# A deeper expert-weight buffer ring paid for with a smaller DMA scratch area

A Trainium2 kernel in Tile, reviewed for correctness before it was run.

## The reference

~~~python
import jax, jax.numpy as jnp
from jax import lax
import numpy as np
D_MODEL = 2048
BATCH = 1
SEQ = 256
DEPTH = 1
POOL_WINDOWS = (2, 4, 8, 16)
N_POOL_GROUPS = len(POOL_WINDOWS)
POOL_WIDTH = D_MODEL // 2
POOL_GROUP = POOL_WIDTH // N_POOL_GROUPS
HEAD_DIM = 128
ATTN_WIDTH = D_MODEL // 2
ATTN_HEADS = ATTN_WIDTH // HEAD_DIM
MOBA_BLOCK = 256
MOBA_TOPK = 3
Q_CHUNK = 64
IN_PROJ_WIDTH = POOL_WIDTH + 3 * ATTN_WIDTH + 2 * D_MODEL
N_GROUPS = 4
EXPERTS_PER_GROUP = 4
N_EXPERTS = N_GROUPS * EXPERTS_PER_GROUP
EXPERT_TOPK = 2
D_EXPERT = D_MODEL // 2
RMS_EPS = 1e-6
NEG_INF = -1e30
kernel_name = "hybrid_pool_moba_hmoe_block"
def rms_norm(x, g):
    xf = x.astype(jnp.float32)
    y = xf * lax.rsqrt(jnp.mean(xf * xf, axis=-1, keepdims=True) + RMS_EPS)
    return (y * g.astype(jnp.float32)).astype(x.dtype)
def alibi_slopes(n_heads):
    return jnp.exp2(-8.0 * jnp.arange(1, n_heads + 1, dtype=jnp.float32) / n_heads)
def pool_mixer(u, w_pool, pool_scale):
    B, S, _ = u.shape
    ug = u.reshape(B, S, N_POOL_GROUPS, POOL_GROUP).astype(jnp.float32)
    cs = jnp.cumsum(ug, axis=1)
    t = jnp.arange(S)
    pooled = []
    for gi, w in enumerate(POOL_WINDOWS):
        c = cs[:, :, gi]
        c_prev = jnp.pad(c, ((0, 0), (w, 0), (0, 0)))[:, :S]
        cnt = jnp.minimum(t + 1, w).astype(jnp.float32)[None, :, None]
        pooled.append((c - c_prev) / cnt)
    pooled = jnp.stack(pooled, axis=2)
    mixed = (pooled - ug).astype(u.dtype)
    y = jnp.einsum('bsgc,gcd->bsgd', mixed, w_pool).reshape(B, S, POOL_WIDTH)
    return y * pool_scale
def moba_attention(q, k, v):
    B, S, H, Dh = q.shape
    s_pad = -(-S // MOBA_BLOCK) * MOBA_BLOCK
    pad = ((0, 0), (0, 0), (0, s_pad - S), (0, 0))
    qh = jnp.pad(q.transpose(0, 2, 1, 3), pad)
    kh = jnp.pad(k.transpose(0, 2, 1, 3), pad)
    vh = jnp.pad(v.transpose(0, 2, 1, 3), pad)
    nb = s_pad // MOBA_BLOCK
    topk = min(MOBA_TOPK, nb)
    kb = kh.reshape(B, H, nb, MOBA_BLOCK, Dh)
    vb = vh.reshape(B, H, nb, MOBA_BLOCK, Dh)
    kmean = jnp.mean(kb.astype(jnp.float32), axis=3)
    slopes = alibi_slopes(H)
    scale = HEAD_DIM ** -0.5
    nq = s_pad // Q_CHUNK
    qc = qh.reshape(B, H, nq, Q_CHUNK, Dh).transpose(2, 0, 1, 3, 4)
    b_ar = jnp.arange(B)[:, None, None, None]
    h_ar = jnp.arange(H)[None, :, None, None]
    blk_pos = jnp.arange(MOBA_BLOCK)
    def chunk(args):
        qi, ci = args
        t = ci * Q_CHUNK + jnp.arange(Q_CHUNK)
        own = (ci * Q_CHUNK) // MOBA_BLOCK
        gate = jnp.einsum('bhqd,bhnd->bhqn', qi.astype(jnp.float32), kmean)
        gate = jnp.where(jnp.arange(nb) < own, gate, NEG_INF)
        _, idx = lax.top_k(gate, topk)
        valid = idx < own
        kg = kb[b_ar, h_ar, idx]
        vg = vb[b_ar, h_ar, idx]
        s_sel = jnp.einsum('bhqd,bhqkcd->bhqkc', qi, kg).astype(jnp.float32) * scale
        pos_sel = idx[..., None] * MOBA_BLOCK + blk_pos
        dist_sel = (t[None, None, :, None, None] - pos_sel).astype(jnp.float32)
        s_sel = jnp.where(valid[..., None], s_sel - slopes[None, :, None, None, None] * dist_sel, NEG_INF)
        ko = lax.dynamic_index_in_dim(kb, own, axis=2, keepdims=False)
        vo = lax.dynamic_index_in_dim(vb, own, axis=2, keepdims=False)
        s_own = jnp.einsum('bhqd,bhcd->bhqc', qi, ko).astype(jnp.float32) * scale
        pos_own = own * MOBA_BLOCK + blk_pos
        dist_own = (t[:, None] - pos_own[None, :]).astype(jnp.float32)
        s_own = jnp.where((dist_own >= 0)[None, None], s_own - slopes[None, :, None, None] * dist_own[None, None], NEG_INF)
        scores = jnp.concatenate([s_sel.reshape(B, H, Q_CHUNK, topk * MOBA_BLOCK), s_own], axis=-1)
        p = jax.nn.softmax(scores, axis=-1).astype(v.dtype)
        p_sel = p[..., :topk * MOBA_BLOCK].reshape(B, H, Q_CHUNK, topk, MOBA_BLOCK)
        p_own = p[..., topk * MOBA_BLOCK:]
        return (jnp.einsum('bhqkc,bhqkcd->bhqd', p_sel, vg)
                + jnp.einsum('bhqc,bhcd->bhqd', p_own, vo))
    outs = lax.map(chunk, (qc, jnp.arange(nq, dtype=jnp.int32)))
    out = outs.transpose(1, 0, 3, 2, 4).reshape(B, s_pad, H * Dh)
    return out[:, :S]
def hier_moe(h, w_r_group, b_r_group, w_r_expert, b_r_expert, w_gate, w_up, w_down):
    hf = h.astype(jnp.float32)
    g_logits = hf @ w_r_group.astype(jnp.float32) + b_r_group.astype(jnp.float32)
    g_prob = jax.nn.softmax(g_logits, axis=-1)
    g_w, g_idx = lax.top_k(g_prob, 1)
    e_logits = jnp.einsum('bsd,gde->bsge', hf, w_r_expert.astype(jnp.float32)) + b_r_expert.astype(jnp.float32)
    e_logits = jnp.take_along_axis(e_logits, g_idx[..., None], axis=2)[:, :, 0]
    top_v, top_i = lax.top_k(e_logits, EXPERT_TOPK)
    top_w = jax.nn.softmax(top_v, axis=-1) * g_w
    flat_i = g_idx * EXPERTS_PER_GROUP + top_i
    combine = jnp.sum(jax.nn.one_hot(flat_i, N_EXPERTS, dtype=jnp.float32) * top_w[..., None], axis=-2)
    a = jnp.einsum('bsd,edf->bsef', h, w_gate)
    u = jnp.einsum('bsd,edf->bsef', h, w_up)
    hid = jax.nn.silu(a) * u * combine[..., None].astype(h.dtype)
    return jnp.einsum('bsef,efd->bsd', hid, w_down)
def setup_inputs(seed: int = 0) -> dict:
    key = jax.random.key(seed)
    ks = jax.random.split(key, 18)
    f32 = jnp.float32
    L = DEPTH
    def nrm(k, shape, scale):
        return jax.random.normal(k, shape, f32) * scale
    return {
        "x": nrm(ks[0], (BATCH, SEQ, D_MODEL), 1.0),
        "norm_mix": 1.0 + nrm(ks[1], (L, D_MODEL), 0.02),
        "w_in": nrm(ks[2], (L, D_MODEL, IN_PROJ_WIDTH), D_MODEL ** -0.5),
        "w_pool": nrm(ks[3], (L, N_POOL_GROUPS, POOL_GROUP, POOL_GROUP), POOL_GROUP ** -0.5),
        "pool_scale": 1.0 + nrm(ks[4], (L, POOL_WIDTH), 0.02),
        "w_branch_pool": nrm(ks[5], (L, POOL_WIDTH, D_MODEL), POOL_WIDTH ** -0.5),
        "w_branch_attn": nrm(ks[6], (L, ATTN_WIDTH, D_MODEL), ATTN_WIDTH ** -0.5),
        "w_out": nrm(ks[7], (L, D_MODEL, D_MODEL), D_MODEL ** -0.5),
        "norm_ffn": 1.0 + nrm(ks[8], (L, D_MODEL), 0.02),
        "w_r_group": nrm(ks[9], (L, D_MODEL, N_GROUPS), D_MODEL ** -0.5),
        "b_r_group": nrm(ks[10], (L, N_GROUPS), 0.01),
        "w_r_expert": nrm(ks[11], (L, N_GROUPS, D_MODEL, EXPERTS_PER_GROUP), D_MODEL ** -0.5),
        "b_r_expert": nrm(ks[12], (L, N_GROUPS, EXPERTS_PER_GROUP), 0.01),
        "w_gate": nrm(ks[13], (L, N_EXPERTS, D_MODEL, D_EXPERT), D_MODEL ** -0.5),
        "w_up": nrm(ks[14], (L, N_EXPERTS, D_MODEL, D_EXPERT), D_MODEL ** -0.5),
        "w_down": nrm(ks[15], (L, N_EXPERTS, D_EXPERT, D_MODEL), D_EXPERT ** -0.5),
        "norm_final": 1.0 + nrm(ks[16], (D_MODEL,), 0.02),
    }
def reference(x, norm_mix, w_in, w_pool, pool_scale, w_branch_pool, w_branch_attn, w_out,
              norm_ffn, w_r_group, b_r_group, w_r_expert, b_r_expert, w_gate, w_up, w_down,
              norm_final):
    B, S, _ = x.shape
    splits = [POOL_WIDTH, POOL_WIDTH + ATTN_WIDTH, POOL_WIDTH + 2 * ATTN_WIDTH,
              POOL_WIDTH + 3 * ATTN_WIDTH, POOL_WIDTH + 3 * ATTN_WIDTH + D_MODEL]
    for l in range(DEPTH):
        h = rms_norm(x, norm_mix[l])
        proj = h @ w_in[l]
        u_pool, q, k, v, gl_pool, gl_attn = jnp.split(proj, splits, axis=-1)
        y_pool = pool_mixer(u_pool, w_pool[l], pool_scale[l]) @ w_branch_pool[l]
        qh = q.reshape(B, S, ATTN_HEADS, HEAD_DIM)
        kh = k.reshape(B, S, ATTN_HEADS, HEAD_DIM)
        vh = v.reshape(B, S, ATTN_HEADS, HEAD_DIM)
        y_attn = moba_attention(qh, kh, vh) @ w_branch_attn[l]
        merged = jax.nn.sigmoid(gl_pool) * y_pool + jax.nn.sigmoid(gl_attn) * y_attn
        x = x + merged @ w_out[l]
        h = rms_norm(x, norm_ffn[l])
        x = x + hier_moe(h, w_r_group[l], b_r_group[l], w_r_expert[l], b_r_expert[l],
                         w_gate[l], w_up[l], w_down[l])
    return rms_norm(x, norm_final)
_drawn_inputs = setup_inputs
def setup_inputs(seed=0):
    import zlib
    import numpy as np
    out = dict(_drawn_inputs(seed))
    spreads = {}
    factors = {'norm_mix': 4.903,
     'pool_scale': 2.81,
     'norm_ffn': 7.661,
     'b_r_group': 27.344,
     'b_r_expert': 22.725,
     'norm_final': 24.525}
    for name, (base, spread) in spreads.items():
        noise = np.random.default_rng([zlib.crc32(name.encode()), seed]).standard_normal(out[name].shape)
        drawn = base * np.exp(spread * noise) if base else spread * noise
        out[name] = __import__('jax').numpy.asarray(drawn.astype(out[name].dtype))
    for name, factor in factors.items():
        out[name] = (out[name] * factor).astype(out[name].dtype)
    return out
~~~

## The kernel before

This version passed the check below.

~~~python
import math
from contextlib import ExitStack
import numpy as np
import concourse.bass as bass
import concourse.tile as tile
from concourse import mybir
from concourse._compat import with_exitstack
from concourse.bass import ds
F32 = mybir.dt.float32
F32R = mybir.dt.float32r
I32 = mybir.dt.int32
U32 = mybir.dt.uint32
BF16 = mybir.dt.bfloat16
AF = mybir.ActivationFunctionType
ALU = mybir.AluOpType
AX = mybir.AxisListType
PSUM = bass.MemoryType.PSUM
P = 128
D = 2048
S = 256
NT = S // P
KD = D // P
PW = 1024
HD = 128
NH = 8
NE = 16
NG = 4
DE = 1024
WINDOWS = (2, 4, 8, 16)
EPS = 1e-6
CAP = 64
NP = NE // 2
BIG = 1e30
KC = 4
CH = KC * 512
NRAW, NXW, NLW = 2, 5, 2
RW = 32
NBUSY = 40
NWARM = 18
@with_exitstack
def block_kernel(ctx, tc, A):
    nc = tc.nc
    out = A["out"]
    pe, act, dve, pool, sp = nc.tensor, nc.scalar, nc.vector, nc.gpsimd, nc.sync
    const = ctx.enter_context(tc.tile_pool(name="const", bufs=1))
    acc = const.tile([P, NT, D], F32, name="acc")
    ident = const.tile([P, P], F32, name="ident")
    tri = const.tile([P, 2, P], BF16, name="tri")
    iota = const.tile([P, CAP + 1], F32, name="iota")
    sel4 = const.tile([P, RW], F32, name="sel4")
    gmix = const.tile([P, KD], F32, name="gmix")
    gffn = const.tile([P, KD], F32, name="gffn")
    pscale = const.tile([P, 8], F32, name="pscale")
    br = const.tile([P, RW], F32, name="br")
    st = const.tile([P, 64], F32, name="st")
    halfc = const.tile([P, 2], F32, name="halfc")
    posm = const.tile([P, NT, NE], F32, name="posm")
    W = const.tile([P, NT, NE], F32, name="W")
    ovf = const.tile([P, 1], I32, name="ovf")
    gfin = const.tile([KD, P], F32, name="gfin")
    wraw = ctx.enter_context(tc.tile_pool(name="wraw", bufs=NRAW))
    ps = ctx.enter_context(tc.tile_pool(name="ps", bufs=2, space=PSUM))
    def pmm(shape=(P, 512), **k):
        return ps.tile(list(shape), F32, name="mm", bufs=4, **k)
    def ptp(shape=(P, 512)):
        return ps.tile(list(shape), F32, name="tp", bufs=2)
    def psc(shape=(P, 512)):
        return ps.tile(list(shape), F32, name="sc", bufs=2)
    act.dma_start(out=gmix, in_=A["norm_mix"])
    pool.memset(halfc, -0.5)
    def sum_eps(ssq, v):
        dve.tensor_reduce(v, ssq, AX.X, ALU.add)
        dve.tensor_scalar(v, v, 1.0 / D, EPS, ALU.mult, ALU.add)
    def rms(part, v0, rstd, k):
        v, y, z = (st[:, c + k:c + k + 1] for c in (40, 42, 44))
        pool.tensor_scalar(v, part, 1.0 / D, v0, ALU.mult, ALU.add)
        pool.tensor_tensor(y, v, halfc[:, 0:1], ALU.pow)
        pool.tensor_tensor(z, y, y, ALU.mult)
        pool.tensor_tensor(z, z, v, ALU.mult)
        pool.tensor_scalar(z, z, -0.5, 1.5, ALU.mult, ALU.add)
        pool.tensor_tensor(rstd, y, z, ALU.mult)
    d16 = [ctx.enter_context(tc.tile_pool(name=f"d16{i}", bufs=1, side="right")) for i in range(2)]
    dense = ctx.enter_context(ExitStack())
    dw, dn = (dense.enter_context(tc.tile_pool(name=n, bufs=2, side="right")) for n in ("dw", "dn"))
    astack = ExitStack()
    atp = astack.enter_context(tc.tile_pool(name="atp", bufs=2, side="right"))
    xstack = ExitStack()
    xp = xstack.enter_context(tc.tile_pool(name="xp", bufs=1))
    xp.tile([P, 24], F32, name="shift")
    xh = xp.tile([P, KD, S], F32R, name="xh")
    xl = xp.tile([P, KD, S], F32R, name="xl")
    dist = atp.tile([P, 384], F32, name="dist", bufs=1)
    warm = atp.tile([P, 256], BF16, name="warm", bufs=1)
    dve.memset(warm, 1.0)
    wps = psc((P, 256))
    for _ in range(NWARM):
        pe.matmul(wps, warm[:, 0:P], warm, start=True, stop=True)
    wr = dn.tile([P, KD, RW], F32, name="wr", bufs=1)
    def home(i, name, dtype, shape):
        return d16[i].tile(list(shape), dtype, name=name, tag="home", bufs=1)
    acts = [home(i, f"act{i}", F32, (P, 2, D)) for i in range(2)]
    def act8(i, a, b):
        return acts[i // 2][:, i % 2, 0:a * b].rearrange("p (a b) -> p a b", b=b)
    def t2(name, shape=(P, 512), dtype=F32):
        return dn.tile(list(shape), dtype, name=name, tag="t2", bufs=4)
    def split_raw(src, raw, parts, also=None):
        n = CH // parts
        for i in range(parts):
            c = slice(i * n, (i + 1) * n)
            sp.dma_start(out=raw[:, c], in_=src[:, c])
        res = []
        for h in range(2):
            wh = dw.tile([P, CH // 2], F32R, name="wh", bufs=2)
            wl = dw.tile([P, CH // 2], F32R, name="wl", bufs=2)
            m = min(n, CH // 2)
            for i in range(CH // 2 // m):
                c = slice(i * m, (i + 1) * m)
                o = slice(h * CH // 2 + i * m, h * CH // 2 + (i + 1) * m)
                act.copy(wh[:, c], raw[:, o])
                if also is not None:
                    also(2 * h + i)
                dve.tensor_tensor(wl[:, c], raw[:, o], wh[:, c].bitcast(F32), ALU.subtract)
            res.append((wh.rearrange("p (k n) -> p k n", n=512), wl.rearrange("p (k n) -> p k n", n=512)))
        return res
    def project(src, nchunk, stat, before=None, loaded=None, parts=1, after=None, also=None):
        res = [pmm() for _ in range(NT)]
        K = nchunk * KC
        for c in range(nchunk):
            if before is not None:
                before(c)
            if c % 2 == 0:
                raw = wraw.tile([P, 2 * CH], F32, name="raw")
            halves = split_raw(src[c], raw[:, c % 2 * CH:(c % 2 + 1) * CH], parts, also if c == 0 else None)
            if loaded is not None:
                loaded(c)
            def high(ki, t):
                k = c * KC + ki
                w = halves[ki // 2][0][:, ki % 2]
                pe.matmul(res[t], stat(0, k, t), w, start=(k == 0), stop=False)
                pe.matmul(res[t], stat(1, k, t), w, start=False, stop=False)
            def low(ki, t):
                k = c * KC + ki
                pe.matmul(res[t], stat(0, k, t), halves[ki // 2][1][:, ki % 2], start=False, stop=(k == K - 1))
            if after is not None and c == nchunk - 1:
                for t in range(NT):
                    for h in range(2):
                        for f in (high, low):
                            for ki in range(2):
                                f(2 * h + ki, t)
                    after(res, t)
            else:
                for h in range(2):
                    for f in (high, low):
                        for ki in range(2):
                            for t in range(NT):
                                f(2 * h + ki, t)
        return res
    rstd = st[:, 2:4]
    xt = [act8(1 + i, 8, S) for i in range(2)]
    def turned(k):
        return xt[k // 8][:, k % 8]
    def load_xt(c, eng, cuts):
        i = 0
        for j in cuts:
            eng.dma_start(out=xt[c // 2][:, 4 * c % 8 + i:4 * c % 8 + j], in_=A["x_t"][c, :, i:j])
            i = j
    def split_x(c, ks=range(4)):
        for k in (4 * c + i for i in ks):
            act.activation(xh[:, k], turned(k), AF.Copy, scale=gmix[:, k:k + 1])
            dve.scalar_tensor_tensor(xl[:, k], turned(k), gmix[:, k:k + 1], xh[:, k].bitcast(F32),
                                     op0=ALU.mult, op1=ALU.subtract)
    def x_first(c):
        if c == 0:
            load_xt(0, act, (1, 2, 4))
    def x_next(c):
        if c + 1 < 4:
            load_xt(c + 1, sp, (4,))
            split_x(c + 1)
    def rows(c):
        if c < NT:
            sp.dma_start(out=acc[:, c], in_=A["x"][c])
    def row_norm():
        for t in range(NT):
            for c in range(4):
                junk = t2("junk")
                act.activation(junk, acc[:, t, c * 512:(c + 1) * 512], AF.Square,
                               accum_out=st[:, 8 + 4 * t + c:9 + 4 * t + c])
            sum_eps(st[:, 8 + 4 * t:11 + 4 * t], st[:, 48 + t:49 + t])
            rms(st[:, 11 + 4 * t:12 + 4 * t], st[:, 48 + t:49 + t], rstd[:, t:t + 1], t)
    def xstat(part, k, t):
        return (xl if part else xh)[:, k, t * P:(t + 1) * P]
    win = A["w_in"]
    def in_block(nb, **kw):
        return project([win[nb, c] for c in range(4)], 4, xstat, **kw)
    band = act8(3, 4, 384)
    u = act8(0, NT, PW)
    r0 = in_block(0, before=x_first, loaded=x_next, parts=4, also=lambda i: split_x(0, (i,)))
    r1 = in_block(1, loaded=rows)
    row_norm()
    for b, r in enumerate((r0, r1)):
        for t in range(NT):
            act.activation(u[:, t, b * 512:(b + 1) * 512], r[t], AF.Copy, scale=rstd[:, t:t + 1])
    wpool = act8(1, 8, 256)
    def tables(c):
        if c == 0:
            sp.dma_start(out=ident, in_=A["c_ident"])
            sp.dma_start(out=pscale, in_=A["pool_scale"])
            sp.dma_start(out=wpool, in_=A["w_pool"].rearrange("p g k n -> p (g k) n"))
            sp.dma_start(out=band, in_=A["c_band"])
        if c == 2:
            sp.dma_start(out=dist, in_=A["c_dist"])
            sp.dma_start(out=iota, in_=A["c_iota"])
            trif = t2("trif", (P, 2, P))
            sp.dma_start(out=trif, in_=A["c_tri"])
            pool.tensor_copy(tri, trif)
            sp.dma_start(out=sel4, in_=A["c_sel"])
            sp.dma_start(out=gffn, in_=A["norm_ffn"])
            sp.dma_start(out=gfin, in_=A["norm_final"])
            sp.dma_start(out=wr, in_=A["w_r"])
            sp.dma_start(out=br, in_=A["b_r"].partition_broadcast(P))
    yph = xp.tile([P, 8, S], F32R, name="yph")
    ypl = xp.tile([P, 8, S], F32R, name="ypl")
    def pooled(g):
        mx = t2("mx", (P, 2, S))
        for j in range(2):
            c = 2 * g + j
            pm = psc((P, S))
            pe.matmul(pm, u[:, 0, c * P:(c + 1) * P], band[:, g, 0:256], start=True, stop=False)
            pe.matmul(pm[:, P:S], u[:, 1, c * P:(c + 1) * P], band[:, g, 256:384], start=False, stop=True)
            act.copy(mx[:, j], pm)
        for j in range(2):
            c = 2 * g + j
            pm = psc((P, S))
            for kk in range(2):
                pe.matmul(pm, wpool[:, 2 * g + kk, j * P:(j + 1) * P], mx[:, kk], start=(kk == 0), stop=(kk == 1))
            act.activation(yph[:, c], pm, AF.Copy, scale=pscale[:, c:c + 1])
            dve.scalar_tensor_tensor(ypl[:, c], pm, pscale[:, c:c + 1], yph[:, c].bitcast(F32),
                                     op0=ALU.mult, op1=ALU.subtract)
    kT = act8(2, NH, S)
    v = act8(3, NT, PW)
    for dst, b0 in ((kT, 4), (None, 2)):
        for b in range(2):
            r = in_block(b0 + b, loaded=tables if b0 + b == 4 else None)
            if b0 + b == 4:
                for g in range(4):
                    pooled(g)
            if b0 == 2 and b == 0:
                dst = qT = act8(1, NH, S)
            elif b0 == 2:
                dst = qT
            for t in range(NT):
                tmp = t2("qk")
                act.activation(tmp, r[t], AF.Copy, scale=rstd[:, t:t + 1])
                tp = ptp((P, 4, P))
                for h in range(4):
                    pe.transpose(tp[:, h], tmp[:, h * P:(h + 1) * P], ident)
                dve.tensor_copy(dst[:, 4 * b:4 * b + 4, t * P:(t + 1) * P], tp)
    for b in range(2):
        r = in_block(6 + b)
        for t in range(NT):
            act.activation(v[:, t, b * 512:(b + 1) * 512], r[t], AF.Copy, scale=rstd[:, t:t + 1])
    oh = xp.tile([P, NH, S], F32R, name="oh")
    ol = xp.tile([P, NH, S], F32R, name="ol")
    scale = HD ** -0.5
    for h in range(NH):
        slope = 2.0 ** (-8.0 * (h + 1) / NH)
        sc = psc((P, 384))
        pe.matmul(sc[:, 0:P], qT[:, h, 0:P], kT[:, h, 0:P], start=True, stop=True)
        pe.matmul(sc[:, P:384], qT[:, h, P:S], kT[:, h, :], start=True, stop=True)
        a = atp.tile([P, 384], F32, name="att", bufs=3)
        dve.scalar_tensor_tensor(a, dist, -slope / scale, sc, op0=ALU.mult, op1=ALU.add)
        sm = atp.tile([P, 8], F32, name="sm", bufs=4)
        dve.tensor_reduce(sm[:, 0:1], a[:, 0:P], AX.X, ALU.max)
        dve.tensor_reduce(sm[:, 1:2], a[:, P:384], AX.X, ALU.max)
        dve.tensor_scalar(sm[:, 2:4], sm[:, 0:2], -scale, None, ALU.mult)
        act.activation(a[:, 0:P], a[:, 0:P], AF.Exp, bias=sm[:, 2:3], scale=scale, accum_out=sm[:, 4:5])
        act.activation(a[:, P:384], a[:, P:384], AF.Exp, bias=sm[:, 3:4], scale=scale, accum_out=sm[:, 5:6])
        dve.reciprocal(sm[:, 6:8], sm[:, 4:6])
        dve.tensor_scalar(a[:, 0:P], a[:, 0:P], sm[:, 6:7], None, ALU.mult)
        dve.tensor_scalar(a[:, P:384], a[:, P:384], sm[:, 7:8], None, ALU.mult)
        tp = ptp((P, 384))
        pe.transpose(tp[:, 0:P], a[:, 0:P], ident)
        pe.transpose(tp[:, P:S], a[:, P:S], ident)
        pe.transpose(tp[:, S:384], a[:, S:384], ident)
        pt = atp.tile([P, 384], F32, name="pt", bufs=2)
        act.copy(pt, tp)
        po = psc((P, S))
        pe.matmul(po, v[:, 0, h * HD:(h + 1) * HD], pt[:, 0:S], start=True, stop=False)
        pe.matmul(po[:, P:S], v[:, 1, h * HD:(h + 1) * HD], pt[:, S:384], start=False, stop=True)
        act.copy(oh[:, h], po)
        dve.tensor_tensor(ol[:, h], po, oh[:, h].bitcast(F32), ALU.subtract)
    astack.close()
    pool.tensor_tensor(wr, wr, gffn.unsqueeze(2).to_broadcast([P, KD, RW]), ALU.mult)
    mT2 = [home(i, f"mT{i}", F32R, (P, 2, 2, KC, S)) for i in range(2)]
    mT = [mT2[j // 2][:, j % 2] for j in range(4)]
    for j in range(4):
        gates = []
        for b0 in (8, 12):
            r = in_block(b0 + j)
            gs = []
            for t in range(NT):
                g_ = t2("gate")
                act.activation(g_, r[t], AF.Sigmoid, scale=rstd[:, t:t + 1])
                gs.append(g_)
            gates.append(gs)
        for bi, (wb, (hi, lo)) in enumerate(((A["w_bp"], (yph, ypl)), (A["w_ba"], (oh, ol)))):
            r = project([wb[j, c] for c in range(2)], 2,
                        lambda part, k, t: (lo if part else hi)[:, k, t * P:(t + 1) * P])
            for t in range(NT):
                dve.tensor_tensor(gates[bi][t], gates[bi][t], r[t], ALU.mult)
        for t in range(NT):
            dve.tensor_tensor(gates[0][t], gates[0][t], gates[1][t], ALU.add)
        for c in range(2):
            tp = ptp((P, 2, S))
            for i in range(2):
                for t in range(NT):
                    pe.transpose(tp[:, i, t * P:(t + 1) * P],
                                 gates[0][t][:, (2 * c + i) * P:(2 * c + i + 1) * P], ident)
            hi, lo = (mT[j][:, p_, 2 * c:2 * c + 2] for p_ in range(2))
            act.copy(hi, tp)
            dve.tensor_tensor(lo, tp, hi.bitcast(F32), ALU.subtract)
    xstack.close()
    moe = ctx.enter_context(ExitStack())
    w2p = moe.enter_context(tc.tile_pool(name="w2p", bufs=NXW, reuse_waits="tile"))
    W3 = ["w30", "w31"]
    ring = ["w2"] * NXW + ["w30"] + ["raw"] * NRAW + ["w31"]
    pools = {"w2": w2p, "raw": wraw}
    names = iter(["w2"] * NXW + ["w4", "w30", "raw", "raw", "w31", "w5"] + ring * 40)
    def slot(names):
        nm = next(names)
        if nm in W3:
            return home(W3.index(nm), nm, F32, (P, 2, CH))
        return pools[nm].tile([P, 2, CH], F32, name=nm)
    def order(get):
        for fh in range(2):
            for m in ("w_gate", "w_up"):
                for c in range(4):
                    yield get(m, fh, c)
        for nb in range(4):
            for c in range(2):
                yield get("w_down", nb, c)
    class Stream:
        def __init__(self, srcs, names, halved=0):
            self.srcs, self.names, self.halved, self.ready, self.n = list(srcs), names, halved, [], 0
        def load(self, count, eng=sp):
            for _ in range(count):
                t_, src = slot(self.names), self.srcs[self.n]
                self.n += 1
                n = 1 if self.n <= len(self.srcs) - self.halved else 2
                for h in range(n):
                    c = slice(h * CH // n, (h + 1) * CH // n)
                    eng.dma_start(out=t_[:, :, c], in_=src[..., c])
                self.ready.append(t_.rearrange("p e (k n) -> p e k n", k=KC))
        def take(self):
            if not self.ready:
                self.load(1)
            return self.ready.pop(0)
    main = Stream((s_ for p_ in range(NP) for s_ in order(lambda m, i, c: A[m][p_, i, c])), names, halved=1)
    r2 = st[:, 4:6]
    rt = moe.enter_context(tc.tile_pool(name="rt", bufs=1))
    L = rt.tile([P, NT, RW], F32, name="L")
    gm = rt.tile([P, NT, 8], F32, name="gm")
    gi = rt.tile([P, NT, 8], U32, name="gi")
    em = rt.tile([P, NT, NE], F32, name="em")
    e8 = rt.tile([P, NT, 8], F32, name="e8")
    ei = rt.tile([P, NT, 8], U32, name="ei")
    fi = rt.tile([P, NT, 4], F32, name="fi")
    sel = rt.tile([P, NT, 4], F32, name="sel")
    ex = rt.tile([P, NT, 4], F32, name="ex")
    sm = rt.tile([P, 8, NT], F32, name="rsm")
    M = rt.tile([P, NT, NE], BF16, name="M")
    lgs = dn.tile([P, NT, P], F32, name="lgs", bufs=1)
    def residual(res, t, nb):
        a = acc[:, t, nb * 512:(nb + 1) * 512]
        dve.tensor_tensor(a, a, res[t], ALU.add)
        junk = t2("junk")
        act.activation(junk, a, AF.Square, accum_out=st[:, 8 + 4 * t + nb:9 + 4 * t + nb])
        if nb == 2:
            sum_eps(st[:, 8 + 4 * t:11 + 4 * t], st[:, 48 + t:49 + t])
        if nb == 3:
            rms(st[:, 11 + 4 * t:12 + 4 * t], st[:, 48 + t:49 + t], r2[:, t:t + 1], t)
    def turn(t, nb):
        a = acc[:, t, nb * 512:(nb + 1) * 512]
        tp = ptp((P, 4, P))
        x2 = t2("x2", (P, 4, P))
        for i in range(4):
            pe.transpose(tp[:, i], a[:, i * P:(i + 1) * P], ident)
        act.copy(x2[:, 0:2], tp[:, 0:2])
        (dve.tensor_copy if nb == 3 else act.copy)(x2[:, 2:4], tp[:, 2:4])
        lg = psc((P, P))
        for i in range(4):
            pe.matmul(lg[i * RW:(i + 1) * RW], wr[:, 4 * nb + i], x2[:, i], start=True, stop=True)
        if nb == 0:
            dve.tensor_copy(lgs[:, t], lg)
        else:
            dve.tensor_tensor(lgs[:, t], lgs[:, t], lg, ALU.add)
    def logits(t):
        lgp = ptp((P, RW))
        pe.matmul(lgp, lgs[:, t], sel4, start=True, stop=True)
        dve.scalar_tensor_tensor(L[:, t], lgp, r2[:, t:t + 1], br, op0=ALU.mult, op1=ALU.add)
    def route(t):
        dve.max(gm[:, t], L[:, t, 0:8])
        dve.max_index(gi[:, t], gm[:, t], L[:, t, 0:8])
        dve.tensor_copy(fi[:, t, 0:1], gi[:, t, 0:1])
        dve.tensor_scalar(sel[:, t], iota[:, 0:4], fi[:, t, 0:1], -BIG, ALU.not_equal, ALU.mult)
        dve.tensor_tensor(em[:, t].rearrange("p (g e) -> p g e", e=4),
                          L[:, t, 8:24].rearrange("p (g e) -> p g e", e=4),
                          sel[:, t].unsqueeze(2).to_broadcast([P, 4, 4]), ALU.add)
        dve.max(e8[:, t], em[:, t])
        dve.max_index(ei[:, t], e8[:, t], em[:, t])
        dve.tensor_copy(fi[:, t, 1:3], ei[:, t, 0:2])
        dve.tensor_scalar(M[:, t], iota[:, 0:NE], fi[:, t, 1:2], None, ALU.is_equal)
        dve.scalar_tensor_tensor(M[:, t], iota[:, 0:NE], fi[:, t, 2:3], M[:, t], op0=ALU.is_equal, op1=ALU.add)
    def place(t):
        pp = psc((P, 512))
        for i in range(t + 1):
            pe.matmul(pp[:, 0:NE], tri[:, 0 if i == t else 1], M[:, i], start=(i == 0), stop=(i == t))
        dve.tensor_tensor(posm[:, t], pp[:, 0:NE], M[:, t], ALU.mult)
    w4stack = ExitStack()
    pools["w4"] = w4stack.enter_context(tc.tile_pool(name="w4", bufs=1, reuse_waits="tile"))
    busy = rt.tile([P, 256], BF16, name="busy")
    spare = []
    sums = [[f() for _ in range(NT)] for f in (psc, ptp, pmm, pmm)]
    early = {2: 2, 4: 1, 6: 1, 8: 1, 10: 1, 12: 1}
    for n in range(16):
        j, nb = n // 4, n % 4
        if n % 2 == 0:
            raw = wraw.tile([P, 2 * CH], F32, name="raw")
        halves = split_raw(A["w_out"][nb, j], raw[:, n % 2 * CH:(n % 2 + 1) * CH], 1)
        if n % 2 == 1:
            main.load(early.get(n - 1, 0))
        def product(part, low, ki, t):
            pe.matmul(sums[nb][t], mT[j][:, part, ki, t * P:(t + 1) * P], halves[ki // 2][low][:, ki % 2],
                      start=(j == 0 and ki == 0 and not (part or low)), stop=(j == 3 and ki == 3 and low == 1))
        def products(h, t):
            for part, low in ((0, 0), (1, 0), (0, 1)):
                for ki in (2 * h, 2 * h + 1):
                    product(part, low, ki, t)
        if n < 15:
            for h in range(2):
                if n < 14:
                    for ki in (2 * h, 2 * h + 1):
                        for t in range(NT):
                            product(0, 0, ki, t)
                            product(1, 0, ki, t)
                    for ki in (2 * h, 2 * h + 1):
                        for t in range(NT):
                            product(0, 1, ki, t)
                else:
                    for t in range(NT):
                        products(h, t)
                        turn(t, h)
            if j == 3:
                for t in range(NT):
                    residual(sums[nb], t, nb)
        else:
            for t in range(NT):
                for h in range(2):
                    products(h, t)
                    if t == 0:
                        turn(h, 2)
                residual(sums[nb], t, nb)
                turn(t, nb)
                logits(t)
                if t == 0:
                    act.copy(busy, acc[:, 0, 3 * 512:3 * 512 + 256])
                    spare.append(sums[nb][0])
    for f in (route, place):
        for t in range(NT):
            f(t)
    dense.close()
    main.load(3)
    mp = moe.enter_context(tc.tile_pool(name="mp", bufs=2, side="right", reuse_waits="tile"))
    w5stack = ExitStack()
    pools["w5"] = w5stack.enter_context(tc.tile_pool(name="w5", bufs=1, side="right", reuse_waits="tile"))
    main.load(1)
    def combine():
        dve.tensor_scalar(sm[:, 0], gm[:, :, 0], -1.0, None, ALU.mult)
        dve.tensor_tensor(sm[:, 2], e8[:, :, 1], e8[:, :, 0], ALU.subtract)
        for t in range(NT):
            act.activation(ex[:, t], L[:, t, 0:4], AF.Exp, bias=sm[:, 0, t:t + 1], accum_out=sm[:, 1, t:t + 1])
        act.activation(sm[:, 3], sm[:, 2], AF.Exp)
        dve.scalar_tensor_tensor(sm[:, 4], sm[:, 3], 1.0, sm[:, 1], op0=ALU.add, op1=ALU.mult)
        dve.reciprocal(sm[:, 5], sm[:, 4])
        dve.tensor_tensor(sm[:, 6], sm[:, 5], sm[:, 3], ALU.mult)
        for t in range(NT):
            dve.tensor_scalar(W[:, t], iota[:, 0:NE], fi[:, t, 1:2], sm[:, 5, t:t + 1], ALU.is_equal, ALU.mult)
            dve.tensor_scalar(em[:, t], iota[:, 0:NE], fi[:, t, 2:3], sm[:, 6, t:t + 1], ALU.is_equal, ALU.mult)
        dve.tensor_tensor(W, W, em, ALU.add)
        cnt = ptp((P, 512))
        for t in range(NT):
            pe.matmul(cnt[:, 0:NE], tri[:, 1], M[:, t], start=(t == 0), stop=(t == NT - 1))
        dve.tensor_reduce(sm[:, 7, 0:1], cnt[:, 0:NE], AX.X, ALU.max)
        dve.tensor_copy(ovf, sm[:, 7, 0:1])
    mp2 = None
    h2 = []
    def keep():
        w5stack.close()
        p_ = moe.enter_context(tc.tile_pool(name="h2p", bufs=1, side="right", reuse_waits="tile"))
        for t in range(NT):
            h2.append(p_.tile([P, D], F32, name=f"h2{t}"))
            for c in range(2):
                act.activation(h2[t][:, c * 1024:(c + 1) * 1024], acc[:, t, c * 1024:(c + 1) * 1024], AF.Copy,
                               scale=r2[:, t:t + 1])
    def experts(stream, pcol, wcols, base, first=False, done=None, ends=None):
        nonlocal mp2
        G = mp.tile([P, NT, P], F32, name="G", bufs=1)
        for t in range(NT):
            pc = pcol(t)
            if base:
                pcb = mp.tile([P, 2], F32, name="pcb", bufs=2)
                dve.tensor_scalar(pcb, pc, -float(base), None, ALU.add)
                pc = pcb
            dve.tensor_tensor(G[:, t].rearrange("p (e s) -> p e s", e=2),
                              iota[:, 1:].unsqueeze(1).to_broadcast([P, 2, CAP]),
                              pc.unsqueeze(2).to_broadcast([P, 2, CAP]), ALU.is_equal)
        xg = mp.tile([P, KD, P], F32, name="xg", bufs=1)
        Gs = G
        if first:
            Gs = mp.tile([P, NT, P], F32, name="scat", bufs=1)
            for t in range(NT):
                dve.tensor_scalar(Gs[:, t], G[:, t], r2[:, t:t + 1], None, ALU.mult)
        def tokens(t, k):
            return acc[:, t, k * P:(k + 1) * P] if first else h2[t][:, k * P:(k + 1) * P]
        def gather(g):
            tp = ptp((P, 2, P))
            for t in range(NT):
                for i in range(2):
                    k = 2 * g + i
                    pe.matmul(tp[:, i], tokens(t, k), Gs[:, t], start=(t == 0 and i == 0),
                              stop=(t == NT - 1 and i == 1))
            dve.tensor_tensor(xg[:, 2 * g:2 * g + 2], tp,
                              gffn[:, 2 * g:2 * g + 2].unsqueeze(2).to_broadcast([P, 2, P]), ALU.mult)
        def mac(dst, lhs, k0, first, last, meanwhile=None):
            ws = stream.take()
            for ki in range(KC):
                if meanwhile is not None and ki % 2 == 0:
                    meanwhile((k0 + ki) // 2)
                for e in range(2):
                    pe.matmul(dst[e * CAP:(e + 1) * CAP], lhs[:, k0 + ki, e * CAP:(e + 1) * CAP], ws[:, e, ki],
                              start=(first and ki == 0), stop=(last and ki == KC - 1))
        def gather_next(g):
            for n in ((1,), (), (2, 3), (4,), (5,), (6,), (7,), ())[g]:
                gather(n)
        gather(0)
        for fh in range(2):
            pa, pu = pmm(), pmm()
            for dst in (pa, pu):
                for c in range(4):
                    mac(dst, xg, 4 * c, c == 0, c == 3, gather_next if fh == 0 and dst is pa else None)
                    if first and fh == 0 and dst is pa and c == 0:
                        for _ in range(NBUSY):
                            pe.matmul(spare[0][:, 0:256], tri[:, 0], busy, start=True, stop=True)
                if fh == 0 and dst is pa:
                    if first:
                        combine()
                    sct = ptp((P, 512))
                    for t in range(NT):
                        pe.transpose(sct[:, t * P:(t + 1) * P], G[:, t], ident)
                    sc = mp.tile([P, NT, P], F32R, name="scat", bufs=1)
                    act.copy(sc, sct[:, 0:S].rearrange("p (t n) -> p t n", t=NT))
                    wp_ = ptp((P, 512))
                    for t in range(NT):
                        pe.matmul(wp_[:, 0:2], G[:, t], wcols(t), start=(t == 0), stop=(t == NT - 1))
                    wsl = mp.tile([P, 1], F32, name="wsl")
                    act.copy(wsl[0:CAP], wp_[0:CAP, 0:1])
                    act.copy(wsl[CAP:P], wp_[CAP:P, 1:2])
                if fh == 1 and dst is pa and first:
                    keep()
            if mp2 is None:
                w4stack.close()
                mp2 = moe.enter_context(tc.tile_pool(name="mp2", bufs=1, reuse_waits="tile"))
            if fh == 0:
                hT = mp2.tile([P, 8, P], F32, name="hT")
            sg = mp2.tile([P, 512], F32, name="sg")
            act.activation(sg, pa, AF.Sigmoid)
            dve.tensor_tensor(sg, sg, pa, ALU.mult)
            dve.tensor_tensor(sg, sg, pu, ALU.mult)
            tp = ptp((P, 4, P))
            for i in range(4):
                pe.transpose(tp[:, i], sg[:, i * P:(i + 1) * P], ident)
            act.copy(hT[:, 4 * fh:4 * fh + 4], tp)
        for nb in range(4):
            if ends is not None and nb == 0:
                for t in range(NT):
                    ends.append(pmm())
                    pe.matmul(ends[t], ident, acc[:, t, 1536:], start=True, stop=False)
            py = pmm()
            end = ends is not None and nb == 3
            for c in range(2):
                mac(py, hT, 4 * c, c == 0, c == 1)
            if end:
                yh, yl = (mp2.tile([P, 512], F32R, name="y", bufs=2) for _ in range(2))
                act.activation(yh, py, AF.Copy, scale=wsl[:, 0:1])
                dve.scalar_tensor_tensor(yl, py, wsl[:, 0:1], yh.bitcast(F32), op0=ALU.mult, op1=ALU.subtract)
                for y in (yh, yl):
                    for t in range(NT):
                        pe.matmul(ends[t], sc[:, t], y, start=False, stop=(y is yl))
                for t in range(NT):
                    done(t, nb, ends[t])
                return
            y = mp2.tile([P, 512], F32, name="y", bufs=2)
            act.activation(y, py, AF.Copy, scale=wsl[:, 0:1])
            for t in range(NT):
                pt = psc()
                pe.matmul(pt, sc[:, t].bitcast(F32), y, start=True, stop=True)
                a = acc[:, t, nb * 512:(nb + 1) * 512]
                dve.tensor_tensor(a, a, pt, ALU.add)
                if done is not None:
                    done(t, nb, a)
    def pair(p_, **kw):
        experts(main, lambda t: posm[:, t, 2 * p_:2 * p_ + 2], lambda t: W[:, t, 2 * p_:2 * p_ + 2],
                0, p_ == 0, **kw)
    r3 = st[:, 6:8]
    part = [st[:, 20 + i:21 + i + 4 * (NT - 1):4] for i in range(4)]
    def broad(o):
        for nb in range(4):
            gb = ptp()
            for i in range(4):
                k = 4 * nb + i
                pe.matmul(gb[:, i * P:(i + 1) * P], ident[0:KD, k:k + 1].to_broadcast([KD, P]), gfin, start=True, stop=True)
            act.copy(o[:, 0, nb * 512:(nb + 1) * 512], gb)
    def block(o, nb, sums):
        c = slice(nb * 512, (nb + 1) * 512)
        for t in range(NT):
            junk = mp2.tile([P, 512], F32, name="sg")
            act.activation(junk, sums[t], AF.Square, accum_out=st[:, 20 + 4 * t + nb:21 + 4 * t + nb])
        for t in (1, 0):
            dve.tensor_tensor(o[:, t, c], sums[t], o[:, 0, c], ALU.mult)
        if nb == 2:
            dve.tensor_tensor(st[:, 50:52], part[0], part[1], ALU.add)
            dve.tensor_tensor(st[:, 50:52], st[:, 50:52], part[2], ALU.add)
            dve.tensor_scalar(st[:, 50:52], st[:, 50:52], 1.0 / D, EPS, ALU.mult, ALU.add)
    def finish(o):
        v, y, z = (st[:, c:c + 2] for c in (40, 42, 44))
        dve.scalar_tensor_tensor(v, part[3], 1.0 / D, st[:, 50:52], op0=ALU.mult, op1=ALU.add)
        pool.tensor_tensor(y, v, halfc, ALU.pow)
        dve.tensor_tensor(z, y, y, ALU.mult)
        dve.scalar_tensor_tensor(z, z, -0.5, v, op0=ALU.mult, op1=ALU.mult)
        dve.scalar_tensor_tensor(r3, z, 1.5, y, op0=ALU.add, op1=ALU.mult)
        for t in range(NT):
            for c0, c1 in ((0, 512), (512, 1024), (1024, 2048)) if t == 0 else ((0, 1024), (1024, 2048)):
                a = o[:, t, c0:c1]
                if t == 1 and c0 == 0:
                    act.activation(a, a, AF.Copy, scale=r3[:, t:t + 1])
                else:
                    dve.tensor_scalar(a, a, r3[:, t:t + 1], None, ALU.mult)
                sp.dma_start(out=out[t, :, c0:c1], in_=a)
    for p_ in range(NP - 1):
        pair(p_)
    ends, sums = [], []
    o = slot(names)
    broad(o)
    def done(t, nb, a):
        sums.append(a)
        if t == NT - 1:
            block(o, nb, sums[-NT:])
    pair(NP - 1, done=done, ends=ends)
    finish(o)
    for t in range(NT):
        act.copy(acc[:, t, 1536:], ends[t])
    nmax = nc.values_load(ovf[0:1, 0:1], min_val=0, max_val=S)
    with tc.If(nmax > CAP):
        with tc.For_i(0, NP, 1) as i:
            pc2 = mp.tile([P, NT, 2], F32, name="pc2", bufs=1)
            wc2 = mp.tile([P, NT, 2], F32, name="wc2", bufs=1)
            for t in range(NT):
                dve.tensor_copy(pc2[:, t], posm[:, t, ds(i * 2, 2)])
                dve.tensor_copy(wc2[:, t], W[:, t, ds(i * 2, 2)])
            for base in range(CAP, S, CAP):
                srcs = order(lambda m, a, c: A[m][ds(i, 1), a, c])
                experts(Stream(srcs, iter(W3 * 12)), lambda t: pc2[:, t], lambda t: wc2[:, t], base)
        o = slot(iter(W3))
        broad(o)
        for nb in range(4):
            block(o, nb, [acc[:, t, nb * 512:(nb + 1) * 512] for t in range(NT)])
        finish(o)
    moe.close()
def _constants():
    c = {}
    c["c_ident"] = np.eye(P, dtype=np.float32)
    tri = np.zeros((P, 2, P), np.float32)
    tri[:, 0] = np.triu(np.ones((P, P), np.float32))
    tri[:, 1] = 1.0
    c["c_tri"] = tri
    c["c_iota"] = np.tile(np.arange(CAP + 1, dtype=np.float32), (P, 1))
    c["c_sel"] = np.tile(np.eye(RW, dtype=np.float32), (P // RW, 1))
    t = np.arange(S)
    d = (t[:, None] - t[None, :]).astype(np.float32)
    d[d < 0] = BIG
    c["c_dist"] = np.concatenate([d[:P, :P], d[P:, :]], axis=1)
    band = np.zeros((P, 4, 384), np.float32)
    for g, w in enumerate(WINDOWS):
        m = np.zeros((S, S), np.float32)
        for q in range(S):
            lo = max(0, q - w + 1)
            m[lo:q + 1, q] = np.float32(1.0) / np.float32(min(q + 1, w))
            m[q, q] -= np.float32(1.0)
        band[:, g, 0:256] = m[:P, :]
        band[:, g, 256:384] = m[P:, P:]
    c["c_band"] = band
    return c
def _layout(i):
    a = {k: np.asarray(v) for k, v in i.items()}
    o = {}
    def blocks(w, k, n):
        return np.ascontiguousarray(w.reshape(k // KC, KC, P, n, 512).transpose(3, 0, 2, 1, 4)).reshape(n, k // KC, P, CH)
    def eblocks(w, k, n):
        e = w.shape[0]
        return np.ascontiguousarray(w.reshape(e // 2, 2, k // KC, KC, P, n, 512).transpose(0, 5, 2, 4, 1, 3, 6)).reshape(
            e // 2, n, k // KC, P, 2, CH)
    o["x"] = a["x"].reshape(NT, P, D)
    o["x_t"] = np.ascontiguousarray(o["x"].reshape(S, 4, 4, P).transpose(1, 3, 2, 0))
    o["w_in"] = blocks(a["w_in"][0], KD, 16)
    o["w_bp"] = blocks(a["w_branch_pool"][0], 8, 4)
    o["w_ba"] = blocks(a["w_branch_attn"][0], 8, 4)
    o["w_out"] = blocks(a["w_out"][0], KD, 4)
    o["w_gate"] = eblocks(a["w_gate"][0], KD, 2)
    o["w_up"] = eblocks(a["w_up"][0], KD, 2)
    o["w_down"] = eblocks(a["w_down"][0], 8, 4)
    o["w_pool"] = np.ascontiguousarray(a["w_pool"][0].reshape(4, 2, P, 256).transpose(2, 0, 1, 3))
    for n, src in (("norm_mix", "norm_mix"), ("norm_ffn", "norm_ffn"), ("pool_scale", "pool_scale")):
        o[n] = np.ascontiguousarray(a[src][0].reshape(-1, P).T)
    wr = np.zeros((D, RW), np.float32)
    wr[:, 0:4] = a["w_r_group"][0]
    wr[:, 8:24] = a["w_r_expert"][0].transpose(1, 0, 2).reshape(D, NE)
    o["w_r"] = np.ascontiguousarray(wr.reshape(KD, P, RW).transpose(1, 0, 2))
    br = np.zeros(RW, np.float32)
    br[0:4] = a["b_r_group"][0]
    br[4:8] = -3e38
    br[8:24] = a["b_r_expert"][0].reshape(NE)
    o["b_r"] = br
    o["norm_final"] = a["norm_final"].reshape(KD, P)
    o.update(_constants())
    return {k: np.ascontiguousarray(v) for k, v in o.items()}
def kernel(**inputs):
    import concourse.bacc as bacc
    from concourse.bass_utils import run_bass_kernel_spmd
    arrays = _layout(inputs)
    nc = bacc.Bacc("TRN2", target_bir_lowering=False, num_devices=1)
    aps, feed = {}, {}
    for name, a in arrays.items():
        feed[f"in_{name}"] = a
        aps[name] = nc.dram_tensor(f"in_{name}", a.shape, mybir.dt.from_np(a.dtype), kind="ExternalInput").ap()
    aps["out"] = nc.dram_tensor("out_0", (NT, P, D), F32, kind="ExternalOutput").ap()
    with tile.TileContext(nc) as tc:
        block_kernel(tc, aps)
    r = run_bass_kernel_spmd(nc, [feed], core_ids=[0])
    return r.results[0]["out_0"].reshape(1, S, D)
~~~

## The change

The change deepens the prefetch of expert weights in the MoE phase. `NXW` rises from 5 to 6, so the `w2` pool holds one more 16 KiB tile, and the `early` table loads one more tile while the output projection still runs. The SBUF for it comes from shrinking the DMA descriptor scratch to 1024 bytes, since every DMA of the kernel is issued from `sp` or `act` and none from GpSimd. The arithmetic and the order of the weights stay the same.

~~~diff
--- before.py
+++ after.py
@@ -32,9 +32,9 @@
 NP = NE // 2
 BIG = 1e30
 KC = 4
 CH = KC * 512
-NRAW, NXW, NLW = 2, 5, 2
+NRAW, NXW, NLW = 2, 6, 2
 RW = 32
 NBUSY = 40
 NWARM = 18
 @with_exitstack
@@ -420,9 +420,9 @@
     pools["w4"] = w4stack.enter_context(tc.tile_pool(name="w4", bufs=1, reuse_waits="tile"))
     busy = rt.tile([P, 256], BF16, name="busy")
     spare = []
     sums = [[f() for _ in range(NT)] for f in (psc, ptp, pmm, pmm)]
-    early = {2: 2, 4: 1, 6: 1, 8: 1, 10: 1, 12: 1}
+    early = {2: 3, 4: 1, 6: 1, 8: 1, 10: 1, 12: 1}
     for n in range(16):
         j, nb = n // 4, n % 4
         if n % 2 == 0:
             raw = wraw.tile([P, 2 * CH], F32, name="raw")
@@ -736,9 +736,9 @@
 def kernel(**inputs):
     import concourse.bacc as bacc
     from concourse.bass_utils import run_bass_kernel_spmd
     arrays = _layout(inputs)
-    nc = bacc.Bacc("TRN2", target_bir_lowering=False, num_devices=1)
+    nc = bacc.Bacc("TRN2", target_bir_lowering=False, num_devices=1, dynamic_dma_scratch_size=1024)
     aps, feed = {}, {}
     for name, a in arrays.items():
         feed[f"in_{name}"] = a
         aps[name] = nc.dram_tensor(f"in_{name}", a.shape, mybir.dt.from_np(a.dtype), kind="ExternalInput").ap()
~~~

## The check

The check is the build for the chip, then a run in the instruction-level simulator with its race detector on. The run must end, and the outputs must be finite and agree with the reference within bounds. The ways it can end:

A. it passes
B. a data race: two accesses to the same memory (SBUF, PSUM or DRAM) that nothing orders, a PSUM bank conflict among them
C. a semaphore race: a wait that different increments can meet, or an increment or clear that is not ordered with a wait and can change what the wait sees
D. deadlock or hang: instructions wait on each other for ever, whether the build finds the cycle, the simulator stops, or the run times out
E. NaN or inf turns up in an output or on the way
F. wrong values: finite, but they differ from the reference by more than the check allows
G. a read of memory that was never written or still holds another tile's data, or an access out of bounds
H. the build refuses the kernel: no space, an operand or instruction that the hardware rules do not allow, or a check of the builder such as low-precision accumulation
I. the chip stops the program with an error

## The review, before the run

The arithmetic is untouched. The risk lies in SBUF space and in the slot rotation that `NXW` drives.

**SBUF space, bytes per partition.** The tightest point is the `w_out` loop, where `w4` is open and `dense` is not yet closed.
- `const`: `acc` 16384, `ident`, `tri` and `gfin` 512 each, `iota` 260, and the small tiles. The sum is 19120, or 19200 with 32-byte padding.
- `wraw`: 2 × 16384 = 32768.
- `w2p`: 6 × 16384 = 98304, where it was 81920.
- `rt`: 1376, including `busy` at 512.
- `w4`: 16384.
- Right side: `d16` 32768, `dw` 16384 (`wh` and `wl`, two of 4096 each), `dn` 11264 (`wr` 2048, four `t2` of 2048, `lgs` 1024).

The total is 228448 padded, or 228368 unpadded. The Trainium skill's page on SBUF gives 224 KiB active per partition less the descriptor scratch. With `dynamic_dma_scratch_size=1024` that leaves 229376 − 1024 = 228352. The request is 96 bytes too large with padding and 16 too large without it.

The old version needed 212064 of 212992, so 928 bytes were free. The change frees 15360 and spends 16384, a net cost of 1024. Any further reservation by the builder makes it worse.

The other phases fit:
- The first phase, with `xp` and `atp`, needs about 187872.
- After `dense.close()`, `mp` (10432) and `w5` replace `dw` and `dn`, for about 227616.
- `mp2` (10240) is smaller than the `w4` it replaces, and `h2p` equals `w5`.

**Slot rotation.** Preloads balance: `early` sums to 8 (six `w2`, `w4`, `w30`). `main.load(3)` takes `raw`, `raw`, `w31`, and `main.load(1)` takes `w5`. That makes 12 names, matching the prefix.

The output tile is doubtful. `o = slot(names)` comes after seven pairs of 24 tiles, so it is name 168, or ring position 156. The ring now has period 10, and 156 mod 10 = 6, which is `"w30"`. The old position was 157 mod 9 = 4, a `w2`, which left four other `w2` slots for the last pair.

`w30` is a `home` tile with `bufs=1`. The last pair takes ring positions 157 to 180, and position 166 is `w30` again. That is its tenth tile, the second chunk of `w_gate` for `fh == 1`.

Its load must wait until `o` is released. `o` is accessed by `block(o, ...)` and `finish(o)`, which need the last pair's results. This is a cycle over one slot, so the version would not build even with enough space. The space check for `w4` concerns a much earlier point of the kernel and should speak first.

**Checked and found safe.**
- `w30` as a preload: it is requested at n = 13. `mT[0]` and `mT[1]`, which share that home, are last read at n = 7.
- Scratch use: no `dma_start` is issued from `pool`, so no software-generated descriptors need the scratch. HWDGE does not use the SBUF descriptor rings.
- `names` length: 12 + 400 entries against 193 needed.
- Overflow path: it has its own `iter(W3 * 12)`, 24 names for 24 tiles, and does not depend on `NXW`.
- PSUM: tags `mm` 4, `tp` 2 and `sc` 2 give 8 banks, unchanged.
- Shapes and dtypes: every slot is `[P, 2, CH]` F32 as before, and the source order in `order` is unchanged.
- Reuse of `xp` memory by `w2p`: Tile tracks it. The sixth buffer lies beyond the 65632 bytes of `xp`.
- Numerics, routing and gather: no line changed.

The least trusted place is `NXW = 6` against the 1024-byte scratch, followed closely by `o = slot(names)` landing on a single-slot tag.

Chances: A 3%, B 1%, C 1%, D 34%, E 0%, F 1%, G 1%, H 58%, I 1%.

Forecast: H

## The result

The version was refused by the build.

~~~text
ValueError: Not enough space for pool "w4" with 16 kb per partition, max_allocated=0 in MemoryType.SB. There was 15.75 kb per partition left
  Pool allocated at kernel.py:420
  line 747, in kernel: block_kernel(tc, aps)
~~~

## The repair

A later version passed the same check. Against the failing version:

~~~diff
--- before.py
+++ after.py
@@ -649,7 +649,7 @@
     for p_ in range(NP - 1):
         pair(p_)
     ends, sums = [], []
-    o = slot(names)
+    o = w2p.tile([P, 2, CH], F32, name="w2")
     broad(o)
     def done(t, nb, a):
         sums.append(a)
@@ -737,7 +737,7 @@
     import concourse.bacc as bacc
     from concourse.bass_utils import run_bass_kernel_spmd
     arrays = _layout(inputs)
-    nc = bacc.Bacc("TRN2", target_bir_lowering=False, num_devices=1, dynamic_dma_scratch_size=1024)
+    nc = bacc.Bacc("TRN2", target_bir_lowering=False, num_devices=1, dynamic_dma_scratch_size=512)
     aps, feed = {}, {}
     for name, a in arrays.items():
         feed[f"in_{name}"] = a
~~~

## Which parts matter

Each of these was run through the same check:

- only the part of the repair at lines 652 to 652 (from `o = slot(names)`) of the failing version: was refused by the build, as before
- only the part of the repair at lines 740 to 740 (from `nc = bacc.Bacc("TRN2", target_bir_lowering=False, num_devices=1, dynam`) of the failing version: deadlocked ("DeadlockException: Deadlock detected! / Tile w30_7014 (needed by I-7015, InstDMACopy from kernel.py::352) is waiting for a slot of tag 'home' of pool 'd160' (bufs=1); all of that tag's slots are held by w30_6821. / Tile mm_7098 (needed by I-7101, InstMatmult from kernel.py::540) is waiting for a slot of tag 'mm' (without tag= or offset=, a tile's tag is its name) of pool 'ps' (bufs=4); all of that tag's slots are held by mm_7002, mm_7003, mm_7094, mm_7096.")

## Why

Two faults sit in this version. The build stopped at the first.

**Space.** `NXW` went from 5 to 6, so `w2p` holds one more tile of 2 × 2048 × 4 = 16384 bytes per partition. `dynamic_dma_scratch_size=1024` pays for it. The Trainium skill's page on SBUF gives 224 KiB active, less 16 KiB of scratch. Taking that as the earlier setting, the change frees 16384 − 1024 = 15360 bytes and spends 16384. It is 1024 short unless the old layout had that much to spare.

The tightest place is `pools["w4"] = ...`, opened while `dense` (`dw`, `dn`) is still open beside `const`, `wraw`, `w2p`, `rt` and `d16`. The message reports 15.75 kb left for a 16 kb pool, a shortage of 256 bytes. The old version therefore had 768 bytes spare, and 768 − 1024 = −256.

**Slot.** The run with only the scratch line repaired got past space and deadlocked.
- `o = slot(names)` follows seven pairs of 24 tiles. It takes name 168, ring position 156, and 156 mod 10 = 6, which is `w30`. That is a `home` tile with `bufs=1`.
- The holder is `w30_6821`. If tiles and instructions share one numbering, `broad(o)` takes 24 numbers. The last pair up to the end of `fh == 0` takes 156 more, so its second `pa, pu` are `mm_7002` and `mm_7003`, as printed.
- The first `mac` of that half takes 7004 to 7013 (tile, DMA, eight matmuls). The second takes `w30_7014` and I-7015. It is the tenth weight tile of the last pair, ring position 166.

In code order `o` is claimed first, then `w30_7014` is wanted. The last uses of `o` come later still, in `block` and `finish(o)`. The load waits for `o` to be released, but those uses need the results of the last pair. `pa` cannot finish without that weight tile.

The second line of the message follows. `pa`, `pu` and the two `ends` (`mm_7094`, `mm_7096`) hold the four `mm` banks, and `py` (`mm_7098`) waits for one. Before the change `o` was position 157 mod 9 = 4, one of five `w2` slots.

**Repair.** Both parts are needed.
- Scratch 512 gives 512 bytes back, which turns −256 into 256 spare. It cures the space fault.
- `o = w2p.tile(..., name="w2")` puts `o` in one of six `w2` slots, leaving five for the last pair. It no longer consumes a name or blocks `w30`. It cures the deadlock. Alone it was refused as before, so it does nothing for space.

**Not settled.** A tile-by-tile sum, padded to 32 bytes, gives 212064 bytes in use before `w4`, while the message implies about 212224. Nothing shown names the other 160. Nor does anything show how small the scratch may become.

## On a chip

Neither fault reaches a chip, because the build refuses the kernel over space and, with that mended, over the slot cycle. By the code and the message, the layout needed 256 bytes more than was left beside the reserved scratch, while its sum still fits the 224 KiB that the SBUF page gives. The slot cycle is a real circular need for one buffer, and no run shows it executed.

## The review in hindsight

The forecast was right. The step that decided it was setting the price against the gain at the tightest pool: "The change frees 15360 and spends 16384, a net cost of 1024." It also named `w4` as the pool that fails and said that the space check would speak before the slot cycle.

The second finding was right too. "156 mod 10 = 6, which is `"w30"`" and the tenth tile of the last pair agree with the tile ids that the scratch-only run reported.

One real flaw is that the margin was off. The review found "96 bytes too large with padding", where the message implies 256, so 160 bytes went uncounted. The verdict survived because the uncounted bytes pushed the same way, which the review allowed for. Had it been as wrong in the other direction, a 96-byte shortage would have turned into a fit. Setting the net cost of 1024 against the old slack of 928 is the same sum and carries the same error.

## What to carry to other kernels

When a buffer ring grows and a reservation shrinks to pay for it, compare the bytes freed with the bytes spent, then test the difference against the slack of the tightest moment, with every pool open at that moment counted. That tells whether the pools fit; whether anything still needs the bytes taken from the reservation is a separate check. When tiles are drawn from a rotating list of tags, a change of the ring's length can move any later draw to another tag. Recount which tag each long-lived tile lands on, and check that no later draw of a single-slot tag must come before that tile's last use. A build error can hide a second fault, as the run with only the scratch line repaired shows.
